# A change to a kernel

A Trainium2 kernel in Tile. Each change is traced through the code before it is run; then its result is given, and at the end why.

## The inputs

From the reference program:

~~~python
D_MODEL = 2048
BATCH = 1
SEQ = 256
DEPTH = 1
HEAD_DIM = 64
N_Q_HEADS = 16
N_KV_HEADS = 2
GQA_GROUP = N_Q_HEADS // N_KV_HEADS
ATTN_WIDTH = N_Q_HEADS * HEAD_DIM
KV_WIDTH = N_KV_HEADS * HEAD_DIM
WINDOW = 128
BLOCK = 128
MIX_WIDTH = D_MODEL
CONV_WIDTH = MIX_WIDTH - ATTN_WIDTH
CONV_GROUP_SIZE = 64
N_CONV_GROUPS = CONV_WIDTH // CONV_GROUP_SIZE
CONV_KERNEL = 31
IN_WIDTH = ATTN_WIDTH + 2 * KV_WIDTH + 2 * CONV_WIDTH
D_FF = 5632
LN_EPS = 1e-5
DEEPNORM_ALPHA = (2.0 * DEPTH) ** 0.25
DEEPNORM_BETA = (8.0 * DEPTH) ** -0.25
ATTN_SCALE = 1.0 / math.sqrt(HEAD_DIM)
kernel_name = "hymba_swa_sink_conformer_conv_macaron_deepnorm"
_drawn_inputs = setup_inputs
def setup_inputs(seed: int = 0) -> dict:
    key = jax.random.key(seed)
    ks = jax.random.split(key, 24)
    L = DEPTH
    nrm = lambda k, shape, s: jax.random.normal(k, shape, jnp.float32) * s
    gain = lambda k, n: 1.0 + nrm(k, (L, n), 0.02)
    return {
        "x": nrm(ks[0], (BATCH, SEQ, D_MODEL), 1.0),
        "ffn1_w_gate": nrm(ks[1], (L, D_MODEL, D_FF), D_MODEL ** -0.5),
        "ffn1_w_up": nrm(ks[2], (L, D_MODEL, D_FF), D_MODEL ** -0.5),
        "ffn1_w_down": nrm(ks[3], (L, D_FF, D_MODEL), D_FF ** -0.5 * DEEPNORM_BETA),
        "ln1_g": gain(ks[4], D_MODEL),
        "ln1_b": nrm(ks[5], (L, D_MODEL), 0.02),
        "w_in": nrm(ks[6], (L, D_MODEL, IN_WIDTH), D_MODEL ** -0.5),
        "b_in": nrm(ks[7], (L, IN_WIDTH), 0.02),
        "attn_sinks": nrm(ks[8], (L, N_Q_HEADS), 0.5),
        "conv_dw_w": nrm(ks[9], (L, CONV_KERNEL, CONV_WIDTH), CONV_KERNEL ** -0.5),
        "conv_dw_b": nrm(ks[10], (L, CONV_WIDTH), 0.02),
        "conv_ln_g": gain(ks[11], CONV_WIDTH),
        "conv_ln_b": nrm(ks[12], (L, CONV_WIDTH), 0.02),
        "w_out": nrm(ks[13], (L, MIX_WIDTH, D_MODEL), MIX_WIDTH ** -0.5 * DEEPNORM_BETA),
        "b_out": nrm(ks[14], (L, D_MODEL), 0.02),
        "ln2_g": gain(ks[15], D_MODEL),
        "ln2_b": nrm(ks[16], (L, D_MODEL), 0.02),
        "ffn2_w_gate": nrm(ks[17], (L, D_MODEL, D_FF), D_MODEL ** -0.5),
        "ffn2_w_up": nrm(ks[18], (L, D_MODEL, D_FF), D_MODEL ** -0.5),
        "ffn2_w_down": nrm(ks[19], (L, D_FF, D_MODEL), D_FF ** -0.5 * DEEPNORM_BETA),
        "ln3_g": gain(ks[20], D_MODEL),
        "ln3_b": nrm(ks[21], (L, D_MODEL), 0.02),
    }
def setup_inputs(seed=0):
    import zlib
    import numpy as np
    out = dict(_drawn_inputs(seed))
    spreads = {}
    factors = {'ln1_g': 2.81,
     'b_in': 6.866,
     'attn_sinks': 48.72,
     'conv_dw_b': 6.252,
     'conv_ln_g': 102.507,
     'conv_ln_b': 102.192,
     'b_out': 29.601,
     'ln2_g': 2.712,
     'ln2_b': 2.874,
     'ln3_g': 23.669,
     'ln3_b': 22.844,
     'ln1_b': 5.714}
    for name, (base, spread) in spreads.items():
        noise = np.random.default_rng([zlib.crc32(name.encode()), seed]).standard_normal(out[name].shape)
        drawn = base * np.exp(spread * noise) if base else spread * noise
        out[name] = __import__('jax').numpy.asarray(drawn.astype(out[name].dtype))
    for name, factor in factors.items():
        out[name] = (out[name] * factor).astype(out[name].dtype)
    return out
~~~

## The kernel

This version passes the check below. Parts that the changes do not touch are left out, as marked.

~~~python
import math
from contextlib import ExitStack
import concourse.bass as bass
import concourse.tile as tile
from concourse import mybir
from concourse._compat import with_exitstack
from concourse.masks import make_identity
F32 = mybir.dt.float32
F32R = mybir.dt.float32r
BF16 = mybir.dt.bfloat16
I32 = mybir.dt.int32
AF = mybir.ActivationFunctionType
ALU = mybir.AluOpType
AX = mybir.AxisListType
PSUM = bass.MemoryType.PSUM
P = 128
D = 2048
S = 256
DFF = 5632
# ... lines 20 to 27 stand in the diff
    ((0, "S"), (2, "C"), (3, "C"), (1, "S"), (4, "C"), (5, "C"), (6, "C"), (7, "C")),
)
SUMMED = (0, 1)
JG = 2
NC_ = D // 512
# ... lines 33 to 39 left out
RSQRT_SEED = float(0x5F3759DF)
RAW_BUFS = 4
RING = 8
LEAD = 7
# ... lines 44 to 50 stand in the diff
ORDER = "ccqqccqqccqqcc"
CAP = 1.6
FILL = 4.0
CONV_AT = (1, 3, 1)
# ... lines 55 to 59 left out
ZB = 5
LN_AT = (
    {0: "z0 z1 z2 z3", 5: "t0 t1 | s0 s1", 6: "l t2 t3 | s2", 7: "l | s3", 8: "l", 9: "l"},
    {0: "z0 z1", 1: "l", 2: "l z2 z3", 3: "w", 6: "t0 t1 | s0", 7: "l t2 t3 | s1", 8: "l | s2", 9: "l | s3", 10: "l"},
)
ATT = ((1, 1, 3, 3, 6, 8, 9), (1, 2, 4, 4, 6, 8, 9))
# ... lines 66 to 71 stand in the diff
        self.xT, self.x_raw, self.xcat = xT, x_raw, xcat
        self.loaded = self.open = self.whole = self.done = self.used = self.now = 0
        self.jobs, self.ready, self.pending, self.sets = [], {}, [], 0
        self.later, self.background, self.backlog = [], None, 0.0
        self.paced, self.soon = False, []
        self.x_left, self.begun, self.places, self.make_places = KT // 2, 0, None, None
        self.most = len(sources)
        n = KT // 2
        self.order = [g * n + t for t in range(TURNS) for g in range(2)]
        self.order += [g * n + t for g in range(2) for t in range(TURNS, n)]
    def get_x(self, k0, nk):
        k = slice(k0, k0 + nk)
        src = self.xT[k0 // 2].rearrange("p (k n) -> p k n", k=2)
        self.nc.sync.dma_start(self.x_raw[:, k], src)
        self.jobs.append((None, self.x_raw[:, k], self.xcat[:, k]))
    def get(self, raw, n, at, width):
        src = self.sources[n][:, at : at + width] if n >= 4 else self.head[n, at // 512]
        self.nc.sync.dma_start(raw[:, at : at + width], src)
        self.jobs.append((n, raw[:, at : at + width], at))
# ... lines 91 to 95 left out
    def placed(self):
        if self.places is None and self.make_places is not None:
            self.places = self.make_places()
        return self.places is not None
    def load(self):
        while self.open < RAW_BUFS and self.loaded < len(self.sources):
            n = self.loaded
            if isinstance(self.sources[n], tuple):
# ... lines 104 to 106 left out
                continue
            if n < 4:
# ... lines 109 to 114 left out
                continue
            raw = self.raw()
            if n < len(self.order) and self.order[n] < KT // 2:
                self.get_x(2 * self.order[n], 2)
            self.get(raw, n, 0, 1024)
            self.jobs.append(("free", None, None))
    def load_set(self, n):
        k = 2 * (self.begun % 2)
        raws = [self.places[:, k], self.places[:, k + 1]]
        self.begun += 1
        self.sets += 1
        self.loaded += 4
        for raw, src in zip(raws, self.sources[n][0]):
            self.nc.sync.dma_start(raw, src)
        for i, work in enumerate((self.zeroth, self.first, self.second, self.third)):
            self.jobs.append((n + i, raws, work))
    def upper(self, n, raw):
        pair = [self.pool.tile([P, 1024], F32R, tag=t, name=f"{t}{n}", bufs=RING) for t in ("hi", "lo")]
        raw = raw if isinstance(raw, list) else [raw]
        w = raw[0].shape[1]
        parts = [[x_, *(t[:, i * w : (i + 1) * w] for t in pair)] for i, x_ in enumerate(raw)]
        for x_, hi, lo in parts:
            self.nc.scalar.copy(hi, x_)
        def lower():
            for x_, hi, lo in parts:
                self.nc.vector.tensor_tensor(out=lo, in0=x_, in1=hi.bitcast(F32), op=ALU.subtract)
            self.vector(1.14 if len(raw) * w == 1024 else 0.6)
            self.ready[n] = pair
# ... lines 143 to 152 left out
    def zeroth(self, n, raws):
        zero = self.upper(n, raws[0])
        self.flush()
        raws.append(zero)
    def first(self, n, raws):
        a, b = ([r[:, :512], r[:, 512:]] for r in raws[:2])
        t = [self.act.tile([P, 512], F32, tag="bc", name=f"sum{n}", bufs=BC) for _ in range(2)]
        raws.append(t)
# ... lines 161 to 178 left out
    def split(self):
# ... lines 180 to 182 left out
        n, raw, at = self.jobs.pop(0)
# ... lines 184 to 199 left out
        else:
# ... lines 201 to 204 left out
            cols = slice(at, at + raw.shape[1])
# ... lines 206 to 218 left out
    def ahead(self, most):
        while most > 0 and self.jobs:
            n = self.jobs[0][0]
            if n is not None and n >= min(self.used + LEAD, self.done + RING, self.most):
# ... lines 223 to 226 left out
    def can(self):
        n = self.jobs[0][0] if self.jobs else None
        return bool(self.jobs) and (n is None or n < min(self.used + LEAD, self.done + RING, self.most))
    def pace(self, us, ending=False):
        self.tensor(us)
        while self.backlog < AHEAD and not ending:
            more = self.can() or self.pending
            if self.soon and (not more or self.whole - self.used >= STOCK):
# ... lines 235 to 255 left out
    def until(self, n=None):
        self.most = len(self.sources) if n is None else self.used + n
    def at(self, delay, work, after=False):
        self.later.append((self.now + delay, after, work))
# ... lines 260 to 263 left out
    def tick(self, us):
        self.tensor(us)
        if self.background is not None:
            self.background()
    def step(self, us=2.6):
        self.now += 1
        self.tensor(us)
        for after in (False, True):
# ... lines 272 to 278 left out
        if self.background is not None:
# ... lines 280 to 284 left out
):
# ... lines 286 to 291 left out
    psA = ctx.enter_context(tc.tile_pool(name="psA", bufs=2, space=PSUM))
    psB, psC = (ctx.enter_context(tc.tile_pool(name=n, bufs=2, space=PSUM)) for n in ("psB", "psC"))
    xcat = act.tile([P, KT, 2, S], F32R, tag="xcat", name="xcat0")
    sources = []
    def add_set(kind, both):
        sources.extend(both if kind == "C" else [(both, n) for n in range(4)])
    def down_order(n):
        half = n // 2
        order = [(c, t) for c in range(NC_) for t in range(half)]
        if n <= NT:
            return order
        return sorted(order, key=lambda x_: (x_[0] // 2, x_[0] < 2 and x_[1] >= half - 2, x_[0], x_[1]))
    def add_ffn(wu, wd, plain):
        for (j0, j1), kinds in zip(PARTS, KINDS):
            for g in range(j0 // JG, j1 // JG, 2):
                if g < plain:
                    sources.extend(wu[g + i, q, h] for i in range(2) for q in range(4) for h in range(2))
# ... lines 309 to 318 stand in the diff
    first = len(sources)
    sources.extend(win[i, h] for i in range(26) for h in range(2))
    for half in (0, 1):
        for c in range(NC_):
            sources.extend(wout[c, 2 * half + g, h] for g in range(2) for h in range(2))
    second = len(sources)
# ... lines 325 to 329 left out
    def new_tokens():
        return act.tile([P, 2, D], F32, tag="xt", name="xt", bufs=1)
    xts = [new_tokens()]
    st = Steps(nc, wpool, sources, head, pooled, xT, xts[0].rearrange("p b (k n) -> p (b k) n", n=S), xcat)
# ... lines 334 to 336 left out
    idle = psA.tile([P, 2, 512], F32, tag="gu", name="idle")
    for _ in range(WARM):
# ... lines 339 to 363 left out
    keep = ctx.enter_context(tc.tile_pool(name="keep", bufs=1, space=bass.MemoryType.DRAM))
    sides = [keep.tile([2, P, D], F32, tag=f"y{n}", name=f"y{n}", bufs=1) for n in range(2)]
    def keep_tokens():
        for n in range(2 * NC_):
            b, cols = n // NC_, slice(n % NC_ * 512, (n % NC_ + 1) * 512)
            def one(b=b, cols=cols):
                t = act.tile([P, 512], F32, tag="bc", name="some", bufs=BC)
                nc.gpsimd.dma_start(t, x[b * P : (b + 1) * P, cols])
                def two():
                    nc.scalar.mul(t, t, ALPHA)
# ... lines 374 to 386 stand in the diff
        return t
    waiting = []
    def settle():
        if waiting:
            waiting.pop(0)()
    def evacuate(ps, b, c, factor, stats, stay=False, at=0):
        width = ps.shape[1]
        x_ = xts[0][:, b, c * 512 + at : c * 512 + at + width]
        y = ps if stay else x_
        nc.vector.scalar_tensor_tensor(out=y, in0=ps, scalar=factor, in1=x_, op0=ALU.mult, op1=ALU.add)
        st.vector(0.66, 0.3)
        if stats is not None:
            settle()
            w = 512 * NC_ // stats[b].shape[1]
            for g in range(0, width, w):
                nc.vector.bn_stats(out=stats[b][:, (512 * c + at + g) // w, :], in_=y[:, g : g + w])
    def new_stats(name, parts=1):
        tiles = [small.tile([P, NC_ * (1 + b), 6], F32, tag=f"st{b}", name=f"{name}{b}", bufs=1) for b in range(2)]
        return [t[:, : NC_ * (parts if b else 1)] for b, t in enumerate(tiles)]
    def rsqrt(var, y, between=()):
# ... lines 407 to 415 left out
        for _ in range(3):
# ... lines 417 to 420 left out
    def norm_to_features(b, stats, par, gcol, xc):
        mv, r = par[:, b, 0:2], par[:, b, 2:3]
        behind = BEHIND if gcol > 0 else SKEW
        zs, tps = {}, []
        def turn(c):
            if c % 2 == 0:
                tps.append(psA.tile([P, 2, 4, P], F32, tag="gu", name=f"tp{b}_{c}"))
            tp = tps[c // 2][:, c % 2]
            for k in range(4):
                nc.tensor.transpose(tp[:, k], zs[c][:, k * P : (k + 1) * P], ident)
        def scale(c):
            tp = tps[c // 2][:, c % 2]
            k4, cols = slice(4 * c, 4 * c + 4), slice(b * P, (b + 1) * P)
            full = zs[c].rearrange("p (k n) -> p k n", k=4)
            for k in range(4):
                g, be = (lnp[:, gcol + n, 4 * c + k : 4 * c + k + 1] for n in range(2))
                nc.scalar.activation(full[:, k], tp[:, k], AF.Identity, scale=g, bias=be)
            nc.scalar.copy(xc[:, k4, 0, cols], full)
            waiting.append(lambda: nc.vector.tensor_tensor(
                out=xc[:, k4, 1, cols], in0=full, in1=xc[:, k4, 0, cols].bitcast(F32), op=ALU.subtract
            ))
        def centre(c):
            zs[c] = act.tile([P, 512], F32, tag="z", name=f"z{b}_{c}", bufs=ZB)
            nc.vector.scalar_tensor_tensor(
                out=zs[c], in0=xts[0][:, b, c * 512 : (c + 1) * 512], scalar=mv[:, 0:1],
                in1=rp.to_broadcast([P, 512]), op0=ALU.subtract, op1=ALU.mult,
            )
        parts = {"z": centre, "t": turn, "s": scale, "l": lambda c: settle(), "w": lambda c: st.until()}
        if b == 0:
            st.until(behind)
        nc.vector.bn_aggr(out=mv, in_=stats[b].rearrange("p c s -> p (c s)"))
# ... lines 452 to 454 left out
        for at, plan in LN_AT[b].items():
            at += behind - SKEW if b == 1 and at >= SKEW else 0
            for late, names in enumerate(plan.split("|")):
                for name in names.split():
                    work = lambda part=parts[name[0]], c=int(name[1:] or 0): part(c)
                    work() if at == 0 else st.at(at, work, late == 1)
    stored = []
    def residuals(par, row, more, eng, start, every):
# ... lines 463 to 472 left out
        for c in range(NC_):
            at = start + 1 + c * every
            def get(c=c, at=at):
                g, be = row_chunk(row, c, f"rg{row}_{c}"), row_chunk(row + 1, c, f"rb{row}_{c}")
                bo = row_chunk(more, c, f"ro{row}_{c}") if more is not None else None
                ys = [xts[0][:, b, c * 512 : (c + 1) * 512] for b in range(2)]
                def on(out, a, b_, op):
                    if eng is nc.vector and op is ALU.add:
                        return lambda: nc.gpsimd.dma_start(out, b_, accum_op=ALU.add)
                    def work():
                        eng.tensor_tensor(out=out, in0=a, in1=b_, op=op)
                        if eng is nc.vector:
                            st.vector(0.6)
                    return (lambda: st.soon.append(work)) if st.paced else work
                work = [lambda: nc.scalar.mul(be, be, ALPHA)]
                if more is not None:
                    work.append(on(be, be, bo, ALU.add))
                for b in range(2):
                    work.append(lambda b=b: nc.scalar.activation(
# ... lines 492 to 494 left out
                if eng is nc.vector:
                    for b in range(2):
                        work.append(lambda b=b: store(b))
                def store(b):
                    nc.gpsimd.dma_start(sides[1][b, :, c * 512 : (c + 1) * 512], ys[b])
                    stored.append((b, c))
                for n, x_ in enumerate(work):
                    st.at(5 + n if more is not None else 3 + n // 3, x_, True)
            st.at(at, get, True)
    def norm_to_rows(b, stats, par, gb, store, kept):
        mv, r = par[:, b, 0:2], par[:, b, 2:3]
        ys = [xts[0][:, b, c * 512 : (c + 1) * 512] for c in range(NC_)]
        ins = [kept.get((b, c), [ys[c]]) for c in range(NC_)]
        nc.vector.bn_aggr(out=mv, in_=stats[b].rearrange("p c s -> p (c s)"))
        def parts(c):
            at = 0
            for y in ins[c]:
                yield y, slice(at, at + y.shape[1])
                at += y.shape[1]
        def scaled(c):
            for y, cols in parts(c):
                nc.vector.scalar_tensor_tensor(
                    out=y, in0=y, scalar=mv[:, 0:1], in1=gb[c][0][:, cols], op0=ALU.subtract, op1=ALU.mult
                )
        def last(c):
            for y, cols in parts(c):
                nc.vector.scalar_tensor_tensor(
                    out=ys[c][:, cols], in0=y, scalar=r, in1=gb[c][1][:, cols], op0=ALU.mult, op1=ALU.add
                )
            store(b, c, ys[c], nc.sync)
        if b == 0:
            scaled(0)
            rsqrt(mv[:, 1:2], r, [lambda c=c: scaled(c) for c in range(1, NC_)])
# ... lines 528 to 542 left out
        if b == 0:
            for c in range(NC_):
                last(c)
        else:
            for work, c in ((scaled, 1), (scaled, 2), (last, 1), (last, 2), (scaled, 3)):
                work(c)
            last(3)
            store(b, 0, ys[0], nc.scalar)
    def mm3(ps, s_hi, s_lo, m_hi, m_lo, start, stop):
        nc.tensor.matmul(ps, s_hi, m_hi, start=start, stop=False)
# ... lines 553 to 559 stand in the diff
            x_ = [block(y, k0 + k, b) for y in lhs]
            n = slice(q * 512, (q + 1) * 512)
            mm3(ps, *x_, w[0][:, n], w[1][:, n], k == 0, k == nk - 1)
    def token_mm_part(ps, lhs, t, nk, b, w, low):
        for q in range(2):
            k = 2 * t + q
            at = (slice(None), k, slice(b * P, (b + 1) * P))
            n = slice(q * 512, (q + 1) * 512)
# ... lines 568 to 572 left out
    def token_group(xc, skew):
        lhs = (xc[:, :, 0, :], xc[:, :, 1, :])
        ps = [(psB, psC)[b].tile([P, 512], F32, tag="acc", name=f"grp{b}") for b in range(2)]
        held = []
        for b in range(2 if skew else 0):
            for t in range(skew):
                if b == 0:
                    held.append(st.take())
# ... lines 581 to 585 left out
                if t == skew - 1:
# ... lines 587 to 590 left out
        for t in range(skew, KT // 2):
# ... lines 592 to 597 left out
    def first_groups(xc, done, begun):
        lhs = (xc[:, :, 0, :], xc[:, :, 1, :])
        both = [[p.tile([P, 512], F32, tag="acc", name=f"grp{b}") for b, p in enumerate((psB, psC))]]
        gu = psA.tile([P, 2, 512], F32, tag="gu", name="grp")
        both.append([gu[:, 0], gu[:, 1]])
        n = 0
        while n < len(st.order):
            if n < 2 * TURNS:
                w = [st.take(), st.take()]
                t = st.order[n]
                for q in range(2):
                    for g in range(2):
                        if n + q == 0:
                            begin(both[g], lhs, w[g])
                            continue
                        for b in range(2):
                            k = 2 * t + q
                            at = (slice(None), k, slice(b * P, (b + 1) * P))
                            cols = slice(q * 512, (q + 1) * 512)
                            mm3(both[g][b], lhs[0][at], lhs[1][at], w[g][0][:, cols], w[g][1][:, cols], False, False)
# ... lines 618 to 623 left out
                continue
            g, t = divmod(st.order[n], KT // 2)
            if n == 2 * TURNS:
                begun()
# ... lines 628 to 635 left out
    def begin(ps, lhs, w):
        for i, (x_, y) in enumerate(((0, 0), (1, 0), (0, 1))):
            for b in range(2):
                nc.tensor.matmul(
                    ps[b], lhs[x_][:, 0, b * P : (b + 1) * P], w[y][:, :512], start=i == 0, stop=False
                )
    def tokens_by_pairs(lhs, k0, nk, factor):
        half = nk // 2
        for c in range(NC_):
            sums = [psB.tile([P, 512], F32, tag="acc", name=f"acc{b}") for b in range(2)]
            for t in range(0, half, 2):
                pair = []
                for b in range(2):
                    for n in range(2):
                        if b == 0:
                            pair.append(st.take())
                        token_mm(sums[b], lhs, k0, t + n, nk, b, pair[n])
# ... lines 653 to 655 left out
                            st.tick(1.36)
                    if t == half - 2:
                        evacuate(sums[b], b, c, factor, None)
                    st.step(1.36)
# ... lines 660 to 674 stand in the diff
                    kept[1, c] = [sums[c][1]] if c < NC_ - 1 else halves
            w = st.take()
            token_mm(sums[c][0], lhs, k0, t, nk, 0, w)
            if t == half - 1:
                evacuate(sums[c][0], 0, c, factor, stats)
            held.append((c, t, w))
            behind = lag if n < half - 1 else 0 if n < len(order) - skew else len(order)
            while len(held) > behind:
                c1, t1, w1 = held.pop(0)
                token_mm(sums[c1][1], lhs, k0, t1, nk, 1, w1)
                st.release()
            if t == half - 1 and not held:
                evacuate(sums[c][1], 1, c, factor, stats, kept is not None and c > 0)
            if n == len(order) - 1 and skew:
                finish(0)
            st.step()
        for n, (c, t, w) in enumerate(held):
            if kept is not None and n == skew - 2:
                for h, ps in enumerate(halves):
                    for _, t, w in held[n:]:
                        for q in range(2):
                            k = 2 * t + q
                            x_ = [block(y, k0 + k, 1) for y in lhs]
                            m = slice(q * 512 + h * 256, q * 512 + (h + 1) * 256)
                            mm3(ps, *x_, w[0][:, m], w[1][:, m], k == nk - 4, k == nk - 1)
                    evacuate(ps, 1, c, factor, stats, True, h * 256)
                for _ in range(2):
                    st.release()
                finish(1)
                break
            ends = kept is not None and n == skew - 3
            token_mm(sums[c][1], lhs, k0, t, 2 * t + 2 if ends else nk, 1, w)
            if ends:
                evacuate(sums[c][1], 1, c, factor, None)
            st.release()
            if t == half - 1:
                evacuate(sums[c][1], 1, c, factor, stats, kept is not None and c > 0)
            if n == skew - 1:
                finish(1)
            st.step()
    def by_sums(kinds, blocks, out, shared):
        one, seven = (p.tile([P, 512], F32, tag="acc", name="sum") for p in (psB, psC))
        mid = psA.tile([P, 2, 512], F32, tag="gu", name="sum")
        two, four = (p.tile([P, 512], F32, tag="acc", name="sum") for p in (psB, psC))
        end = psA.tile([P, 2, 512], F32, tag="gu", name="sum")
        bank = {1: one, 7: seven, 5: mid[:, 0], 6: mid[:, 1], 2: two, 4: four, 3: end[:, 0], 0: end[:, 1]}
        final = kinds.rindex("S")
        uses = {k: kinds.count("S") for k in (1, 5, 6, 7)}
        uses |= {k: kinds.count("S") + 2 * kinds.count("C") for k in (2, 3, 4)} | {0: 2 * kinds.count("C")}
        left, ending = dict(uses), [False]
        def product(k, x_, w, half):
            cols = slice(half * 512, (half + 1) * 512)
            left[k] -= 1
            mm3(bank[k], *x_, w[0][:, cols], w[1][:, cols], left[k] == uses[k] - 1, left[k] == 0)
            st.pace(PACE, ending[0])
        for n, kind in enumerate(kinds):
            if kind == "S":
                at = lambda name, n=n: blocks(n, name)
                u = [st.take() for _ in range(2)]
                product(1, at("11"), u[0], 0)
                product(5, at("S1"), u[1], 0)
                product(6, at("S2"), u[1], 1)
                u.append(st.take())
                product(7, at("S3"), u[2], 0)
# ... lines 739 to 742 left out
                u.append(st.take())
                product(4, at("22"), u[3], 0)
                product(3, at("S4"), u[2], 1)
# ... lines 746 to 751 left out
                continue
            for i, (p, q) in enumerate(((2, 4), (3, 0))):
                w = st.take()
                for k, row, at in ((p, "1", (0, i)), (q, "2", (1, i))):
                    ending[0] = n == len(kinds) - 1 and k in (3, 0)
                    for half in range(2):
                        product(k, blocks(n, row + "12"[half]), w, half)
                    if n == len(kinds) - 1 and i == 0:
                        out(at, bank[k])
                if n == len(kinds) - 1 and i == 1:
                    for k, at in ((p, (0, i)), (q, (1, i))):
# ... lines 763 to 778 stand in the diff
                st.vector(0.62, 0.3)
            def shared(bank, tmp=tmp):
                tmp.extend(act.tile([P, 512], F32, tag="z", name="part", bufs=ZB) for k in range(4))
                nc.scalar.mul(tmp[0], bank[1], factor)
                add(tmp[1], bank[6], tmp[0])
# ... lines 784 to 789 stand in the diff
                place = side[1 - at[0], :, (c + at[1]) * 512 : (c + at[1] + 1) * 512]
                if more:
                    nc.gpsimd.dma_start(place, t, accum_op=ALU.add)
# ... lines 793 to 799 stand in the diff
            xs = pool.tile([P, len(SUMMED), 2, 4, P], F32R, tag="xs", name="xs", bufs=1)
            def sums_of(n):
                k = 2 * SUMMED[n]
                full = act.tile([P, 2, 2, P], F32, tag="z", name="full", bufs=ZB)
                part = act.tile([P, 4, P], F32, tag="z", name="sums", bufs=ZB)
                both = [x_[:, k : k + 2].bitcast(F32) for x_ in lhs]
                nc.vector.tensor_tensor(
                    out=full.rearrange("p k b n -> p k (b n)"), in0=both[0], in1=both[1], op=ALU.add
                )
                block_sums(part, [full[:, 0, 0], full[:, 0, 1], full[:, 1, 0], full[:, 1, 1]])
                nc.scalar.copy(xs[:, n, 0], part)
                nc.vector.tensor_tensor(out=xs[:, n, 1], in0=part, in1=xs[:, n, 0].bitcast(F32), op=ALU.subtract)
            def block_sums(out, x_):
                for o, y, z, op in (
                    (out[:, 0], x_[0], x_[2], ALU.add), (out[:, 2], x_[1], x_[0], ALU.subtract),
                    (out[:, 1], out[:, 0], x_[1], ALU.subtract), (out[:, 3], x_[3], out[:, 1], ALU.subtract),
# ... lines 816 to 818 left out
            def up_blocks(t, name):
                if name[0] == "S":
                    return [xs[:, SUMMED.index(t), i, int(name[1]) - 1] for i in range(2)]
                k, b = 2 * t + int(name[1]) - 1, 2 - int(name[0])
                return [x_[:, k, b * P : (b + 1) * P] for x_ in lhs]
# ... lines 824 to 830 stand in the diff
                    if not gated:
                        gated.append(pool.tile([P, 4, 4, 2, 32], F32, tag="ht", name="ht"))
                    f = slice(2 * (g % 2), 2 * (g % 2) + 2)
                    sides = [x_.rearrange("p (f j n) -> p f j n", f=2, j=4) for x_ in (sl, ps[:, JG * P :])]
                    nc.vector.tensor_tensor(out=gated[0][:, f, :, b], in0=sides[0], in1=sides[1], op=ALU.mult)
                    st.vector(0.33)
                def group(g, ps):
                    for b in range(2):
                        sl = act.tile([P, JG * P], F32, tag="z", name="sl", bufs=ZB)
                        nc.scalar.activation(sl, ps[b][:, : JG * P], AF.Silu)
# ... lines 841 to 847 stand in the diff
                    far = dram.tile([4, 32, 4, 2 * P], F32, tag="far", name="far")
                    for t in range(4):
                        nc.gpsimd.dma_start(far[:, :, t].rearrange("f r n -> r f n"), hr[32 * t : 32 * t + 32])
                    hf = pool.tile([P, 8 * P], F32, tag="ht", name="hf")
                    nc.gpsimd.dma_start(hf, far.rearrange("f r t n -> (f r) (t n)"))
                    def parted(at, src):
                        hi, lo = (x_[:, at : at + src.shape[1]] for x_ in (hh, hl))
                        if len(src.shape) == 4:
                            hi, lo = (x_.rearrange("p k (t i) -> p k t i", t=4) for x_ in (hi, lo))
                        nc.scalar.copy(hi, src)
                        nc.vector.tensor_tensor(out=lo, in0=src, in1=hi.bitcast(F32), op=ALU.subtract)
# ... lines 859 to 878 stand in the diff
                        st.vector(0.62, 0.3)
                    def shared(bank):
                        tmp.extend(act.tile([P, 512], F32, tag="z", name="part", bufs=ZB) for k in range(4))
                        nc.scalar.copy(tmp[0], bank[1])
                        add(tmp[1], bank[6], tmp[0])
# ... lines 884 to 891 stand in the diff
                        nc.scalar.activation(y[:, : JG * P], y[:, : JG * P], AF.Silu)
                    def gates():
                        for at, k in places.items():
                            gate(g + at[1], 1 - at[0], tmp[k], tmp[k][:, : JG * P])
                        turn((g - j0 // JG) // 2, gated.pop())
                    by_sums("".join(kind for _, kind in ups), lambda n, name: up_blocks(ups[n][0], name), out, shared)
                    st.at(1, gates)
                g = j0 // JG
                if part == 0:
                    if xc is xcat:
                        first_groups(xc, group, lambda: [
                            st.at(2 * m + 1, lambda m=m: sums_of(m), True) for m in range(len(SUMMED))
                        ])
                        begun()
                    else:
                        group(0, token_group(xc, skew))
                        begun()
                        group(1, token_group(xc, 0))
                        for m in range(len(SUMMED)):
                            st.at(2 * m + 2, lambda m=m: sums_of(m), True)
                        group(2, token_group(xc, 0))
                        group(3, token_group(xc, 0))
# ... lines 914 to 927 stand in the diff
    lnp = const.tile([P, 4, KT], F32, name="lnp")
    const.tile([P, 40], F32, name="fill")
    def begun1():
        load_constants()
        nc.sync.dma_start(lnp, ln_cols)
        keep_tokens()
    def more_places():
        return act.tile([P, 4, 1024], F32, tag="xt", name="more", bufs=1)
# ... lines 936 to 942 stand in the diff
    nc.gpsimd.memset(eps, EPS)
    def prepare3(pool):
        nc.scalar.activation(small.tile([P, 1], F32, tag="rs_v", name="rs_s"), eps, AF.Sqrt)
        for c in range(NC_):
            g = act.tile([P, 512], F32, tag="z", name=f"g3{c}", bufs=ZB)
            nc.sync.dma_start(g, rows[5, c * 512 : (c + 1) * 512].partition_broadcast(P))
            rows3.append((g, row_chunk(6, c, f"b3{c}")))
    def store(b, c, y, queue):
        queue.dma_start(out[b * P : (b + 1) * P, c * 512 : (c + 1) * 512], y)
# ... lines 952 to 958 stand in the diff
    psA, psB, psC = env["psA"], env["psB"], env["psC"]
    x1, mm3, tokens_by = env["x1"], env["mm3"], env["tokens_by"]
    bias, cw_sb, cp_sb, nsink, psink = (env[k] for k in ("bias", "cw_sb", "cp_sb", "nsink", "psink"))
    ident, mask = env["ident"], env["mask"]
    blk = [slice(b * P, (b + 1) * P) for b in range(2)]
    with tc.tile_pool(name="mix", bufs=1) as pool:
# ... lines 965 to 976 left out
        def turn_first():
            tq = psA.tile([P, 2, 512], F32, tag="gu", name="tq")
# ... lines 979 to 991 left out
        def features(ps):
            for half in range(2):
                w = st.take()
                for narrow in range(2):
                    for q in range(8):
                        k = 8 * half + q
                        n = slice(q * P, (q + 1) * P)
# ... lines 999 to 1005 left out
                if half == 0:
                    st.step(1.64)
        def joined(ps, out, bias_col=None):
            part = pool.tile([P, S], F32, tag="sg", name="part", bufs=2)
            nc.scalar.copy(part, ps[:, S:])
            taps(FILL)
            if bias_col is None:
                nc.vector.tensor_tensor(out=out, in0=ps[:, :S], in1=part, op=ALU.add)
            else:
                nc.vector.scalar_tensor_tensor(
                    out=out, in0=ps[:, :S], scalar=bias_col, in1=part, op0=ALU.add, op1=ALU.add
# ... lines 1017 to 1022 left out
        def start(lane, i, hc, taps_, ends):
            acc = psC.tile([P, 512], F32, tag="acc", name="conv")[:, :S]
            last = len(taps_) - 1 if ends else None
            lane.extend((k, n == 0, n == last, i, hc, acc) for n, k in enumerate(taps_))
            return acc
        def fill(lane, other):
            if todo:
                i, hc = todo.pop(0)
                starts.append(i)
                start(lane, i, hc, range(CK), True)
            elif len(starts) == NT and len(other) > 3:
                half = [x_[0] for x_ in other[:-1]][len(other) // 2 :]
                i, hc = other[0][3:5]
                other[:] = [x_ for x_ in other if x_[0] not in half]
                acc = start(lane, i, hc, half, False)
                starts.append(lambda: nc.vector.tensor_tensor(out=cv[:, i], in0=acc, in1=cv[:, i], op=ALU.add))
# ... lines 1039 to 1050 left out
        def tap(k, first, last, i, hc, acc):
            out, x_, w = cv[:, i] if last else acc, hc[:, k : k + S], cw_sb[:, i, k : k + 1]
# ... lines 1053 to 1074 left out
        def attend(i):
            qT = qTs.pop(i)
            sc = psA.tile([P, 2, 512], F32, tag="gu", name="sc")
# ... lines 1078 to 1120 left out
            def turn():
                tp = psA.tile([P, 2, 512], F32, tag="gu", name="tp")
                for h in range(2):
                    for n in range(3):
                        nc.tensor.transpose(
                            tp[:, h, n * P : (n + 1) * P], pr[:, h, n * P : (n + 1) * P], ident
                        )
                nc.scalar.copy(pT, tp[:, :, : 3 * P])
                st.tensor(0.7)
                tps.append(tp)
# ... lines 1131 to 1147 left out
        st.background = taps
        nconv, nq = 0, 2
        for kind in ORDER:
# ... lines 1151 to 1168 left out
            tk = psA.tile([P, 2, 512], F32, tag="gu", name="tk")
# ... lines 1170 to 1187 left out
                zt = psA.tile([P, 2, 512], F32, tag="gu", name="zt")
# ... lines 1189 to 1209 left out
        st.background = conv_end
# ... lines 1211 to 1215 left out
        stats = env["new_stats"]("stm")
        x2 = act.tile([P, KT, 2, S], F32R, tag="xcat", name="xcat2")
# ... lines 1218 to 1221 left out
def _layout(inputs):
# ... lines 1223 to 1225 left out
    def cols(w, n):
        return halves(w.reshape(KT, P, n, P).transpose(2, 1, 0, 3).reshape(n, P, KT * P))
    def halves(w):
# ... lines 1229 to 1242 left out
    order = np.concatenate([qcols, np.arange(1024, 3328)])
# ... lines 1244 to 1246 left out
    for kind in ORDER:
# ... lines 1248 to 1281 left out
def kernel(**inputs):
# ... lines 1283 to 1287 left out
    for name, a in _layout(inputs).items():
        a = np.ascontiguousarray(a)
        arrays[f"in_{name}"] = a
        args.append(nc.dram_tensor(f"in_{name}", a.shape, mybir.dt.from_np(a.dtype), kind="ExternalInput").ap())
    args.append(nc.dram_tensor("out_0", (S, D), F32, kind="ExternalOutput").ap())
# ... lines 1293 to 1297 left out
~~~

## The check

Each version is built for the chip and then run in the instruction-level simulator with its race detector on. The run must end, and the outputs must be finite and agree with the reference within bounds. A version can fail by a data race, a semaphore race, a deadlock, NaN or inf, wrong values, a read of memory that it has not written, or a refusal by the build. The simulator fills memory that was never written with NaN and refuses most reads of bytes that still belong to an earlier tile. Tile gives a tile its slot at its first write; tiles of one tag take their slots in the order in which the code first writes them, while other ready work may be reordered; a deadlock over slots is found when the kernel is built.

## Change 1, to the kernel above

~~~diff
--- before.py
+++ after.py
@@ -20,8 +20,8 @@
 KT = D // P
 JT = DFF // P
 PARTS = ((0, 16), (16, 32), (32, 44))
-KINDS = ("SCCSCSCC", "SCCSCSCC", None)
-BLOCKS = {"S": 7, "C": 4}
+KINDS = ("SCCSCSCC", "SCCSCSCC", "SCCSCC")
+BLOCKS = {"S": 7, "C": 4, "L": 8}
 UP = (
     ((2, "C"), (3, "C"), (0, "S"), (4, "C"), (1, "S"), (5, "C"), (6, "C"), (7, "C")),
     ((0, "S"), (2, "C"), (3, "C"), (1, "S"), (4, "C"), (5, "C"), (6, "C"), (7, "C")),
@@ -44,7 +44,7 @@
 SKEW = 6
 BEHIND = 7
 AHEAD = 1.2
-PACE = 0.68
+PACE = 0.64
 STOCK = 3
 LAST = 8
 BC = 6
@@ -66,6 +66,8 @@
 ENGINES = {getattr(mybir.EngineType, e) for e in ("PE", "DVE", "Activation", "Pool", "SP")}
 def up_of(g, j0, plain):
     return 0 if g == plain else 2 if g == j0 // JG else 1
+def blocks_of(columns):
+    return lambda kind: BLOCKS["L" if kind == "S" and columns < NC_ else kind]
 class Steps:
     def __init__(self, nc, pool, sources, head, pooled, xT, x_raw, xcat):
         self.nc, self.pool, self.sources, self.head, self.pooled = nc, pool, sources, head, pooled
@@ -309,10 +311,10 @@
                 else:
                     for t, kind in UP[up_of(g, j0, plain)]:
                         add_set(kind, [wu[g + i, t // 2, t % 2] for i in range(2)])
-            if kinds is None:
-                sources.extend(wd[c, j0 // 4 + t // 2, t % 2] for c, t in down_order(j1 - j0))
-                continue
             for c in range(0, NC_, 2):
+                if c > 0 and j1 == JT:
+                    sources.extend(wd[c + i, t // 2, t % 2] for i in range(2) for t in range(j0 // 2, j1 // 2))
+                    continue
                 for t, kind in enumerate(kinds, j0 // 2):
                     add_set(kind, [wd[c + i, t // 2, t % 2] for i in range(2)])
     add_ffn(wu1, wd1, 2)
@@ -374,13 +376,13 @@
                     nc.gpsimd.dma_start(sides[0][b, :, cols], t, accum_op=ALU.add)
                 st.at(2, two, True)
             st.at(96 + 8 * n, one, True)
-    def tokens_back(side):
-        xts[0] = new_tokens()
-        st.places = st.make_places = None
-        for h in range(2):
-            for b in range(2):
-                cols = slice(h * 1024, (h + 1) * 1024)
-                nc.gpsimd.dma_start(xts[0][:, b, cols], side[b, :, cols])
+    def tokens_back(side, h):
+        if h == 1:
+            xts[0] = new_tokens()
+            st.places = st.make_places = None
+        for b in range(2):
+            cols = slice(h * 1024, (h + 1) * 1024)
+            nc.gpsimd.dma_start(xts[0][:, b, cols], side[b, :, cols])
     def row_chunk(r, c, name):
         t = act.tile([P, 512], F32, tag="bc", name=name, bufs=BC)
         nc.sync.dma_start(t, rows[r, c * 512 : (c + 1) * 512].partition_broadcast(P))
@@ -553,7 +555,10 @@
         nc.tensor.matmul(ps, s_hi, m_lo, start=False, stop=False)
         nc.tensor.matmul(ps, s_lo, m_hi, start=False, stop=stop)
     def block(x_, k, b):
-        return x_[:, k, b * P : (b + 1) * P] if x_.shape[2] == S else x_[:, 2 * k + b]
+        if x_.shape[2] == S:
+            return x_[:, k, b * P : (b + 1) * P]
+        kinds = KINDS[-1]
+        return x_[:, sum(4 if y == "C" else 8 for y in kinds[: k // 2]) + 2 * (k % 2) + b]
     def token_mm(ps, lhs, k0, t, nk, b, w):
         for q in range(2):
             k = 2 * t + q
@@ -660,15 +665,17 @@
     def tokens_by(lhs, k0, nk, factor, stats, finish, kept=None, lag=0):
         half = nk // 2
         order = down_order(nk)
+        if k0 == 0:
+            order = [x_ for x_ in order if x_[0] > 1]
         skew = 0 if finish is None else SKEW if kept is None else LAST
         held, sums, halves = [], {}, []
         for n, (c, t) in enumerate(order):
             if t == 0:
                 sums[c] = [psB.tile([P, 512], F32, tag="acc", name="acc0")]
-                if kept is not None and c in (1, 2):
-                    gu = psA.tile([P, 2, 512], F32, tag="gu", name="acc1")
-                    sums[c].append(gu[:, 0])
-                    halves.append(gu[:, 1, :256])
+                if kept is not None and c == 2:
+                    gus = [psA.tile([P, 2, 512], F32, tag="gu", name="acc1") for _ in range(2)]
+                    sums[c].append(gus[0][:, 0])
+                    halves.extend(gu[:, 1, :256] for gu in gus)
                 else:
                     sums[c].append(psC.tile([P, 512], F32, tag="acc", name="acc1"))
                 if kept is not None and c > 0:
@@ -763,16 +770,16 @@
                         out(at, bank[k])
                 st.release()
                 st.step(0)
-    def down_by_sums(hh, hl, kinds, factor, side, more):
-        firsts = [sum(BLOCKS[k] for k in kinds[:t]) for t in range(len(kinds))]
+    def down_by_sums(hh, hl, kinds, factor, side, more, columns, last):
+        firsts = [sum(map(blocks_of(columns), kinds[:t])) for t in range(len(kinds))]
         places = {
-            "S": ("11", "22", "12", "S1", "S2", "S3", "S4"),
+            "S": ("21", "11", "22", "12", "S1", "S2", "S3", "S4")[-blocks_of(columns)("S"):],
             "C": ("21", "11", "22", "12"),
         }
         def blocks(t, name):
             n = firsts[t] + places[kinds[t]].index(name)
             return hh[:, n], hl[:, n]
-        for c in range(0, NC_, 2):
+        for c in range(0, columns, 2):
             tmp, places_ = [], {(0, 0): 0, (0, 1): 2, (1, 0): 1, (1, 1): 3}
             def add(out, ps, other):
                 nc.vector.scalar_tensor_tensor(out=out, in0=ps, scalar=factor, in1=other, op0=ALU.mult, op1=ALU.add)
@@ -784,6 +791,8 @@
                 add(tmp[2], bank[5], tmp[1])
                 add(tmp[1], bank[7], tmp[1])
                 add(tmp[3], bank[5], tmp[1])
+                if last is not None:
+                    last()
             def leave(at, ps, c=c, tmp=tmp):
                 t = tmp[places_[at]]
                 add(t, ps, t)
@@ -793,7 +802,7 @@
                 else:
                     nc.gpsimd.dma_start(place, t)
             by_sums(kinds, blocks, leave, shared)
-    def ffn(xc, tag, skew, begun, prepare, finish, places, back, kept=None):
+    def ffn(xc, tag, skew, begun, prepare, finish, places, kept=None):
         with tc.tile_pool(name=f"ffn{tag}", bufs=2) as pool:
             st.act, st.make_places = act, places
             lhs = (xc[:, :, 0, :], xc[:, :, 1, :])
@@ -824,7 +833,8 @@
             for part, ((j0, j1), kinds) in enumerate(zip(PARTS, KINDS)):
                 n = j1 - j0
                 ends = part == len(PARTS) - 1
-                count = 2 * n if kinds is None else sum(BLOCKS[k] for k in kinds)
+                columns = 2 if ends else NC_
+                count = sum(map(blocks_of(columns), kinds))
                 hh, hl = (pool.tile([P, count, P], F32R, tag=t, name=f"{t}{part}", bufs=1) for t in ("hh", "hl"))
                 gated = []
                 def gate(g, b, ps, sl):
@@ -841,7 +851,7 @@
                         gate(g, b, ps[b], sl)
                     if g % 2:
                         turn(g // 2, gated.pop())
-                def turn(g, ht, hh=hh, hl=hl, kinds=kinds):
+                def turn(g, ht, hh=hh, hl=hl, kinds=kinds, ends=ends, of=blocks_of(columns)):
                     hr = pool.tile([P, 4, 2 * P], F32, tag="ht", name="hr")
                     nc.vector.transpose(hr.rearrange("p f n -> p (f n)"), ht.rearrange("p f j b n -> p (f j b n)"))
                     st.vector(1.25)
@@ -859,20 +869,19 @@
                         st.vector(src.shape[1] * 0.13 + 0.08)
                     def split(hf, t):
                         full = hf.rearrange("p (t k i) -> p k t i", t=4, k=8)
-                        if kinds is None:
-                            return parted(8 * g + 4 * t, full[:, 4 * t : 4 * t + 4])
                         kind = kinds[2 * g + t]
-                        at = sum(BLOCKS[k] for k in kinds[: 2 * g + t])
+                        at = sum(map(of, kinds[: 2 * g + t]))
                         some = full[:, 4 * t : 4 * t + 4]
                         if kind == "C":
                             return parted(at, some)
                         sums = act.tile([P, 4, P], F32, tag="z", name="sums", bufs=ZB)
                         view = sums.rearrange("p k (t i) -> p k t i", t=4)
                         block_sums(view, [some[:, k] for k in range(4)])
-                        parted(at, some[:, 1:])
-                        parted(at + 3, sums)
+                        n = of(kind) - 4
+                        parted(at, some[:, 4 - n :])
+                        parted(at + n, sums)
                     st.at(6, lambda: st.soon.extend([lambda t=t: split(hf, t) for t in range(2)]))
-                def pair(g, ups, last):
+                def pair(g, ups):
                     tmp, places = [], {(0, 0): 0, (0, 1): 2, (1, 0): 1, (1, 1): 3}
                     def add(out, ps, other):
                         nc.vector.tensor_tensor(out=out, in0=ps, in1=other, op=ALU.add)
@@ -884,8 +893,6 @@
                         add(tmp[2], bank[5], tmp[1])
                         add(tmp[1], bank[7], tmp[1])
                         add(tmp[3], bank[5], tmp[1])
-                        if last is not None:
-                            last()
                     def out(at, ps):
                         y = tmp[places[at]]
                         add(y, ps, y)
@@ -914,14 +921,26 @@
                     g = plain = 2 if xc is xcat else 4
                 st.paced = True
                 while g < j1 // JG:
-                    pair(g, UP[up_of(g, j0, plain)], back if kinds is None and g + 2 >= j1 // JG else None)
+                    pair(g, UP[up_of(g, j0, plain)])
                     g += 2
-                if kinds is not None:
-                    down_by_sums(hh, hl, kinds, 0.5, sides[xc is not xcat], part > 0 or xc is not xcat)
+                side = sides[xc is not xcat]
+                down_by_sums(
+                    hh, hl, kinds, 0.5, side, part > 0 or xc is not xcat, columns, (lambda: tokens_back(side, 1)) if ends else None
+                )
+                if not ends:
                     continue
+                tokens_back(side, 0)
                 st.paced = False
-                st.at(6, lambda: prepare(pool))
+                st.at(1, lambda: prepare(pool))
                 stats = new_stats(f"st{tag}", 1 if kept is None else 2)
+                def stats_of(b, c):
+                    w = 512 * NC_ // stats[b].shape[1]
+                    for g in range(0, 512, w):
+                        y = xts[0][:, b, c * 512 + g : c * 512 + g + w]
+                        nc.vector.bn_stats(out=stats[b][:, (512 * c + g) // w, :], in_=y)
+                for c in range(2):
+                    for b in range(2):
+                        st.at(4 + 2 * c + b, lambda b=b, c=c: stats_of(b, c))
                 tokens_by((hh, hl), 0, n, 0.5, stats, lambda b: finish(b, stats), kept)
     def params(name):
         return small.tile([P, 2, 4], F32, tag=name, name=name, bufs=1)
@@ -936,7 +955,7 @@
     x1 = act.tile([P, KT, 2, S], F32R, tag="xcat", name="xcat1")
     par1, par2, par3 = params("par1"), params("par2"), params("par3")
     ffn(xcat, "1", 0, begun1, lambda pool: None, lambda b, s: norm_to_features(b, s, par1, 0, x1),
-        lambda: None if st.x_left else more_places(), lambda: tokens_back(sides[0]))
+        lambda: None if st.x_left else more_places())
     x2 = mixer(tc, nc, locals())
     rows3, kept = [], {}
     eps = small.tile([P, 1], F32, tag="eps", name="eps", bufs=1)
@@ -952,7 +971,7 @@
     ffn(
         x2, "2", BEHIND, lambda: residuals(par2, 3, None, nc.vector, 1, 2), prepare3,
         lambda b, s: norm_to_rows(b, s, par3, rows3, store, kept),
-        lambda: more_places() if len(stored) == 2 * NC_ else None, lambda: tokens_back(sides[1]), kept,
+        lambda: more_places() if len(stored) == 2 * NC_ else None, kept,
     )
 def mixer(tc, nc, env):
     act, small, st = env["act"], env["small"], env["st"]
~~~

### Trace

1. Hunks in order.
 - `KINDS[2]` becomes "SCCSCC"; `BLOCKS` gains "L": 8; `PACE` goes from 0.68 to 0.64; `blocks_of` is new.
 - `add_ffn` reorders the weights of part 2.
 - `tokens_back` takes a half `h` (tag "xt", `sides`).
 - `block` indexes `hh`/`hl` by `KINDS[-1]`.
 - `tokens_by` drops columns 0 and 1 when `k0 == 0` and takes two "gu" tiles at c == 2.
 - `down_by_sums` gains `columns` and `last`; `ffn` loses `back`.
 - `count`, `turn` and `split` use `blocks_of`; `pair` loses `last`.
 - The tail of part 2 calls `down_by_sums`, both halves of `tokens_back`, `prepare` at 1 and the new `stats_of`.

2. Weight order. Part 2 has j0 = 32, j1 = 44. For c = 0, `enumerate(kinds, 16)` adds S, C, C, S, C, C with t = 16..21: 4+2+2+4+2+2 = 16 sources. `by_sums` takes four per S and two per C, also 16. For c = 2 the plain list gives `wd[2, 8..10, 0..1]`, then `wd[3, ...]`. `down_order(12)` filtered by `x_[0] > 1` gives (2,0)..(2,5), (3,0)..(3,5). The old index `j0 // 4 + t // 2` was 8..10 too. Weights match users one for one.

3. Block layout. `columns` = 2 for part 2, so S has 8 blocks: count = 8+4+4+8+4+4 = 32. Parts 0 and 1 have 3·7 + 5·4 = 41 under the same tags, so the slots do not grow. In `split`, n = `of(kind) - 4`: for 8, `some[:, 0:]` fills at..at+3 and the sums at+4..at+7; for 7, `some[:, 1:]` fills three and the sums start at at+3. `places` sliced `[-8:]` or `[-7:]` names the same order. `block(k=6, b=1)`: sum over kinds[:3] = 8+4+4 = 16, plus 0, plus 1 = 17, the second block of t = 3, name "11". `up_blocks` reads "11" as k even, b = 1, so it agrees. k = 11, b = 1 gives 8+4+4+8+4 = 28, plus 3 = 31, the last block.

4. Does a feature-shaped operand fall into the new branch? `xc[:, :, 0, :]` has shape[2] = 256 = S and takes the first return; `hh` has 128. The mixer's call of `tokens_by` is left out; its `k0` decides whether the filter hits it. The weights for `wout` run over two halves and `tokens_by_pairs` also takes a `k0`, which points to a second half with nonzero `k0`, but the line is unseen.

5. Are the blocks of t = 4 and 5 traced before their reads in `down_by_sums`? The last pair queues `st.at(1, gates)`; `gates` calls `turn`, which does `st.at(6, ...)`, so the splits enter `st.soon` at step 7 and leave through `pace`. Before kind 4 come S, C, C, S. Each C shows two `st.step(0)`, one per weight: 4 steps. The S tail is left out; one step per weight would give 12 in all, with the seventh inside the second C, and seven paced products of the second S left to emit two C splits of about 0.6 each. For t = 2 and 3 the splits come from the pair before, a full pair earlier. Parts 0 and 1 reach their last group after three S and three C, so part 2 has less margin. The printed lines show no failure here, but the margin rests on the unseen S steps.

6. The "xt" slot. `places` of tag "xt" holds raw S sets. `last` runs in `shared`, which belongs to the final S of the only pass (`range(0, 2, 2)` is one trip, so it runs once). By then all four weights of that S were taken, so every set has been read; the later sources of this part are C and plain ones, which use `raw`. `new_tokens()` is first written by the gpsimd DMA, after the readers of the old tile. No cycle: those readers wait for nothing behind this DMA.

7. DRAM order on `side`. Half 1 reads columns 1024:2048, which parts 0 and 1 accumulated; part 2 accumulates only `(c + at[1]) * 512` with c = 0, columns 0:1024. `tokens_back(side, 0)` is traced after `by_sums` returns, thus after all four `leave` accumulates. The Trainium skill says two DMAs on one engine are unordered without a semaphore; `sides` are pool tiles, whose read-after-write Tile turns into waits. `keep_tokens` needs step 96 + 56 + 2 = 154; the read-back is later than before, so no token is missed.

8. Token values. Columns 0 and 1 arrive whole, 0.5·product being added by `factor` in `leave`; columns 2 and 3 get theirs in `evacuate`. Nothing is counted twice.

9. Statistics. `stats_of` runs at delays 4..7; `tokens_by` makes 11 steps before `finish(0)` at n = 11, so `bn_aggr` follows. With kept, b = 1 has w = 256: c = 0 fills 0,1; c = 1 fills 2,3; `evacuate` at c = 2 fills 4,5 and the halves at c = 3 fill 6,7. For b = 0 the indices are 0..3. No hole.

10. The tail with kept, LAST = 8, half = 6: held begins at n = 4 and ends as (2,4),(2,5),(3,0)..(3,5), eight pairs against RING = 8. At post-loop n = 1, t = 5 evacuates `sums[2][1]`; n = 5 is (3,3), stopping at k = 7; n = 6 starts the halves at k = 8. Banks: `gus[0][:, 0]`, `gus[0][:, 1, :256]`, `gus[1][:, 1, :256]`, all distinct, so no `first_mm` clears another group (the Trainium skill's zero region is one whole bank). `kept[1, 1]` no longer exists; `kept.get` falls back to `ys[1]`, which holds the value.

11. Slots of "z". `prepare3` now comes at step 1 and takes four of five. The four `tmp` tiles of `down_by_sums` free after their `leave` DMAs, which need no later weight; the C splits use no "z". The sync queue may pause, without a cycle. The "bc" chunks take four of six; the "bc" tiles that `first` takes for the S sets of part 2 are last read before `prepare3`.

12. Weighing. Indices, banks, sums and slots close. The riskiest new access is the read of the t = 4, 5 blocks in `down_by_sums`, carried by seven steps that S, C, C, S should supply; the second risk is the unseen `k0` of the mixer. Neither shows a fault in print, so a pass is the forecast, with reading unwritten blocks as the likeliest alternative.

Verdict before the run: it passes the check (chance of passing: 75 in 100).

### Result

The version read memory that it had not written, or went out of bounds.

~~~text
RuntimeError: Attempt to read data for psum tensor acc1_14535 (id: 274) accessed memory that's potentially conflicting with
  - sum_14254 (line 724, id: 269)
~~~

## Trying a fix

The message says a read of `acc1` (id 274) met bytes still belonging to `sum` (id 269). Counting the change's shift, line 724 is `mid = psA.tile(...)`, tag "gu", the slot one of the `gus` tiles takes over. In `tokens_by` with `kept`, the order is now 12 long, `half` is 6 and `skew` is 8. `behind` tests `n < half - 1` first, so n == 4 gets `lag` = 0 and is drained, though it is not below 12 - 8 = 4. `held` ends with seven entries, not step 10's eight. At n == 6 `held[n:]` is only (3,5), k = 10, 11; `k == nk - 4` never starts the halves, so they accumulate onto the old tile. The filter on `order` set this off. This repair holds the last `skew` pairs whatever `half` is; testing that first also cures the surplus release and keeps `LAST`.

~~~diff
--- before.py
+++ after.py
@@ -686,5 +686,5 @@
                 evacuate(sums[c][0], 0, c, factor, stats)
             held.append((c, t, w))
-            behind = lag if n < half - 1 else 0 if n < len(order) - skew else len(order)
+            behind = len(order) if n >= len(order) - skew else lag if n < half - 1 else 0
             while len(held) > behind:
                 c1, t1, w1 = held.pop(0)
~~~

Pairs n = 4 to 11 are now held, eight in all. (3,3) stops at k = 7, and (3,4) and (3,5) start both halves at k = 8 and release two sets, so takes and releases match. Eight held sets equal `RING`, as before the change with 24 pairs. The first feed-forward call is unaffected: 12 - 6 exceeds `half - 1`. The risk left is a second fault in the left-out lines of `norm_to_rows` or the mixer, or a slot cycle at the tail. Chance of passing: 80 in 100.

The patched version passed the check.

The patched version passes the check, which confirms the cause; it was not run on a chip. The patch cures the fault: the last eight pairs are held and the first matmul of each half carries its start. It gives up no part of the change, and only the drain at n = 4 goes, which the tail does not allow. Setting `LAST` to 7 would by the printed code also line up held pairs and tail, though no run tested it.

## Why change 1 failed

The first matmul of a group must carry the start where an earlier group left the bank's bits set and its data is not zero, and here the number of held pairs decides whether one does. Before the change `order` had 24 entries, so holding began at 16, beyond `half - 1`, and eight pairs were held.

A chip would be harmed: the Trainium skill's PSUM page says a matmul without `first_mm` adds where the bit is set, and the sums' matmuls set those bits. Stale sums would enter the output (not run).

The trace in hindsight. Step 10 failed: "held begins at n = 4 and ends as (2,4),(2,5),(3,0)..(3,5), eight pairs". It assumed that `skew` entries are always held and did not evaluate `lag if n < half - 1 else 0 if n < len(order) - skew else len(order)` at n = 4, where 4 < 5 picks `lag` = 0. The call from `ffn` passes no `lag`, and the default is printed.

Its later positions are each one off. Its bank argument, that the halves lie in distinct banks, is true, but without a start nothing clears the bits that the sums left set in them. Step 12's "Indices, banks, sums and slots close" carries step 10's miscount on: the index `k == nk - 4` is never reached.

Step 5's open margin was no fault here: the patched version keeps those lines and passes.

To carry over. When a change shortens a loop that holds back its last entries, evaluate the hold condition at the new threshold and count the held entries, then check that the index carrying `start` is still among those the tail visits.
